# A change to a kernel

A Trainium2 kernel in raw Bass. Each change is traced through the code before it is run; then its result is given, and at the end why.

## The inputs

From the reference program:

~~~python
D_MODEL = 1024
BATCH = 1
SEQ = 512
DEPTH = 1
GRID_W = 64
NA_HEADS = 8
NA_HEAD_DIM = 64
NA_WIDTH = NA_HEADS * NA_HEAD_DIM
WIN_H_MAX = 8
WIN_W = 16
GLA_HEADS = 4
GLA_DK = 64
GLA_DV = 128
GLA_KEY_WIDTH = GLA_HEADS * GLA_DK
GLA_VAL_WIDTH = GLA_HEADS * GLA_DV
GLA_GATE_RANK = 16
GLA_GATE_NORMALIZER = 16.0
GLA_CHUNK = 64
MIX_WIDTH = NA_WIDTH + GLA_VAL_WIDTH
IN_SIZES = (NA_WIDTH, NA_WIDTH, NA_WIDTH, GLA_KEY_WIDTH, GLA_KEY_WIDTH, GLA_VAL_WIDTH, GLA_VAL_WIDTH, GLA_GATE_RANK, GLA_GATE_RANK)
IN_PROJ_WIDTH = sum(IN_SIZES)
N_GROUPS = 4
EXPERTS_PER_GROUP = 8
N_EXPERTS = N_GROUPS * EXPERTS_PER_GROUP
TOP_K_IN_GROUP = 2
D_FF_EXPERT = 512
RMS_EPS = 1e-6
kernel_name = 'hybrid_na_gla_hiermoe_encoder'
_drawn_inputs = setup_inputs
def setup_inputs(seed: int = 0) -> dict:
    key = jax.random.key(seed)
    ks = jax.random.split(key, 20)
    nrm = lambda k, shape, scale: jax.random.normal(k, shape, jnp.float32) * scale
    L = DEPTH
    return {
        'x': nrm(ks[0], (BATCH, SEQ, D_MODEL), 1.0),
        'norm_mix_g': 1.0 + nrm(ks[1], (L, D_MODEL), 0.01),
        'w_in': nrm(ks[2], (L, D_MODEL, IN_PROJ_WIDTH), D_MODEL ** -0.5),
        'w_g2_f': nrm(ks[3], (L, GLA_GATE_RANK, GLA_KEY_WIDTH), GLA_GATE_RANK ** -0.5),
        'b_g_f': nrm(ks[4], (L, GLA_KEY_WIDTH), 0.1),
        'w_g2_b': nrm(ks[5], (L, GLA_GATE_RANK, GLA_KEY_WIDTH), GLA_GATE_RANK ** -0.5),
        'b_g_b': nrm(ks[6], (L, GLA_KEY_WIDTH), 0.1),
        'gla_norm_g': 1.0 + nrm(ks[7], (L, GLA_DV), 0.01),
        'rpb': nrm(ks[8], (L, NA_HEADS, 2 * WIN_H_MAX - 1, 2 * WIN_W - 1), 0.02),
        'w_out': nrm(ks[9], (L, MIX_WIDTH, D_MODEL), MIX_WIDTH ** -0.5),
        'norm_ffn_g': 1.0 + nrm(ks[10], (L, D_MODEL), 0.01),
        'w_grp': nrm(ks[11], (L, D_MODEL, N_GROUPS), D_MODEL ** -0.5),
        'b_grp': nrm(ks[12], (L, N_GROUPS), 0.01),
        'w_exp': nrm(ks[13], (L, D_MODEL, N_EXPERTS), D_MODEL ** -0.5),
        'b_exp': nrm(ks[14], (L, N_EXPERTS), 0.01),
        'w_gate': nrm(ks[15], (L, N_EXPERTS, D_MODEL, D_FF_EXPERT), D_MODEL ** -0.5),
        'w_up': nrm(ks[16], (L, N_EXPERTS, D_MODEL, D_FF_EXPERT), D_MODEL ** -0.5),
        'w_down': nrm(ks[17], (L, N_EXPERTS, D_FF_EXPERT, D_MODEL), D_FF_EXPERT ** -0.5),
        'final_norm_g': 1.0 + nrm(ks[18], (D_MODEL,), 0.01),
    }
def setup_inputs(seed=0):
    import zlib
    import numpy as np
    out = dict(_drawn_inputs(seed))
    spreads = {}
    factors = {'norm_mix_g': 2.865,
     'b_g_f': 2.755,
     'gla_norm_g': 6.659,
     'rpb': 8.0,
     'norm_ffn_g': 3.817,
     'b_grp': 5.223,
     'b_exp': 5.499,
     'final_norm_g': 5.814}
    for name, (base, spread) in spreads.items():
        noise = np.random.default_rng([zlib.crc32(name.encode()), seed]).standard_normal(out[name].shape)
        drawn = base * np.exp(spread * noise) if base else spread * noise
        out[name] = __import__('jax').numpy.asarray(drawn.astype(out[name].dtype))
    for name, factor in factors.items():
        out[name] = (out[name] * factor).astype(out[name].dtype)
    return out
~~~

## The kernel

This version passes the check below. Parts that the changes do not touch are left out, as marked.

~~~python
from contextlib import ExitStack
import concourse.bass as bass
from concourse import mybir
ALU = mybir.AluOpType
ACT = mybir.ActivationFunctionType
AX = mybir.AxisListType
F32 = mybir.dt.float32
BF16 = mybir.dt.bfloat16
U32 = mybir.dt.uint32
I32 = mybir.dt.int32
P = 128
D = 1024
T = 512
TT = T // P
KC = D // P
GRID_W = 64
ROWS = T // GRID_W
WIN_W = 16
NA_HEADS, NA_DIM = 8, 64
PAIRS = NA_HEADS // 2
BLK_W = P // ROWS
BLOCKS = GRID_W // BLK_W
KEY_W = 2 * BLK_W
NKEY = KEY_W * ROWS
KEY_START = [min(max(b * BLK_W - WIN_W // 2, 0), GRID_W - KEY_W) for b in range(BLOCKS)]
BIAS_VAR = [0, 1, 1, 2]
RPB_H, RPB_W = 2 * ROWS - 1, 2 * WIN_W - 1
RPB_RUN = RPB_W * (ROWS - 1) + KEY_W + WIN_W
RPB_PAD = WIN_W
GLA_HEADS, DK, DV = 4, 64, 128
CHUNK = 64
NCH = T // CHUNK
HP = GLA_HEADS // 2
RANK = 16
GROUPS, PER_GROUP = 4, 8
EXPERTS = GROUPS * PER_GROUP
FF = 512
FC = FF // P
SLOTS = 64
RING = 3
EPS = 1e-6
NEG = -1e30
LOWEST = -3e38
UNIT_BANKS = 2
V_BANKS = [6, 7, 0, 1]
POOL_TILES = 2
IN_NQ, IN_NK, IN_NV, IN_GQK, IN_GV, IN_GR, IN_LR = 0, 512, 1024, 1536, 2048, 2560, 3072
def words(kib):
    return int(kib * 256)
def mixer_and_moe(nc, x, rpb, w_in, w_g2, b_g, gla_g, g_mix, w_out, g_ffn, g_ffn_T, w_r, b_r, w_gate, w_up, w_down, g_fin,
                  c_small, c_mask, c_scan, out, limit=SLOTS):
    with ExitStack() as ctx:
        arena = ctx.enter_context(nc.sbuf_tensor("arena", [P, words(207)], F32))
        pbank = [ctx.enter_context(nc.psum_tensor(f"bank{i}", [P, 512], F32)) for i in range(8)]
        upper_b = ctx.enter_context(nc.sbuf_tensor("upper_b", [P, P], BF16))
        ones_b = ctx.enter_context(nc.sbuf_tensor("ones_b", [P, P], BF16))
        both_b = ctx.enter_context(nc.sbuf_tensor("both_b", [P, TT, EXPERTS], BF16))
        rows_out = nc.dram_tensor("rows_out", [EXPERTS * SLOTS, D], F32).ap()
        def sem(name):
            return ctx.enter_context(nc.semaphore(name))
        def at(kib, *shape):
            n = 1
            for s in shape:
                n *= s
            v = arena[:, words(kib):words(kib) + n]
            if len(shape) == 2:
                return v.rearrange("p (a b) -> p a b", b=shape[1])
            if len(shape) == 3:
                return v.rearrange("p (a b c) -> p a b c", b=shape[1], c=shape[2])
            return v
        hT = at(0, KC, T)
        w_buf = [at(16, KC, 512), at(32, KC, 512)]
        bias = at(48, NA_HEADS, 3, NKEY)
# ... lines 74 to 100 left out
        gla_gb = at(163, DV)
        s_prev = at(163, 4, NCH, DV)
        yT = at(163, KC, T)
        gv = at(179, TT, 512)
# ... lines 105 to 120 left out
        def take(n):
            v = small[:, pos[0]:pos[0] + n]
            pos[0] += n
            return v
        ident, upper, causal, iota = take(128), take(128), take(64), take(SLOTS)
        gmix, bg = take(8), take(4)
        b_r_sb = take(GROUPS + EXPERTS)
        gffn = take(KC)
        ssq, root, rstd = take(TT), take(TT), take(TT)
        dec = take(4 * NCH).rearrange("p (m n) -> p m n", m=4)
        oss, oroot, orstd = (take(16).rearrange("p (t h) -> p t h", t=TT) for _ in range(3))
        nmax, psum_, rsum = (take(32).rearrange("p (u h) -> p u h", h=2) for _ in range(3))
# ... lines 133 to 140 left out
        def rtake(*shape):
            n = 1
            for s in shape:
                n *= s
            v = rt[:, rpos[0]:rpos[0] + n]
            rpos[0] += n
            assert rpos[0] <= 768
            if len(shape) == 2:
                v = v.rearrange("p (a b) -> p a b", b=shape[1])
            return v
# ... lines 151 to 186 left out
        xT_done, hT_act, hT_vec = sem("xT_done"), sem("hT_act"), sem("hT_vec")
        unit_done, unit_evicted = sem("unit_done"), sem("unit_evicted")
        gates_done, z_done, abs_done, expa_done = sem("gates_done"), sem("z_done"), sem("abs_done"), sem("expa_done")
        softp_done, g_done, scan_done, d1_done = sem("softp_done"), sem("g_done"), sem("scan_done"), sem("d1_done")
# ... lines 191 to 193 left out
        r_step, rg_done, bias_done = sem("r_step"), sem("rg_done"), sem("bias_done")
        kT_done, k_rows_done, scores_done = sem("kT_done"), sem("k_rows_done"), sem("scores_done")
        st_zero, sb_copied, st_done = sem("st_zero"), sem("sb_copied"), sem("st_done")
        state_done, state_used = sem("state_done"), sem("state_used")
# ... lines 198 to 204 left out
        wo_done, x1_done, sumsq2_done, ms2_done = sem("wo_done"), sem("x1_done"), sem("sumsq2_done"), sem("ms2_done")
# ... lines 206 to 235 left out
        def h2_by_chunk(t):
            return h2[t % 2].rearrange("p (q k) -> p k q", k=KC)
        block = ctx.enter_context(nc.Block())
        groups = [("lr", None, IN_LR), ("gqk", 0, IN_GQK), ("gv", 1, IN_GV), ("gr", 0, IN_GR),
                  ("nq", 1, IN_NQ), ("nk", 0, IN_NK), ("nv", 1, IN_NV)]
        @block.sync
        def _(sp):
            for t in range(TT):
                sp.dma_start(x1[:, t], x_d[t]).then_inc(x_in_sb[t], 16)
                if t == 0:
                    sp.dma_start(small[:, 0:384], c_small).then_inc(small_in, 16)
            sp.dma_start(gmix, g_mix).then_inc(consts_in, 16)
            sp.dma_start(bg, b_g).then_inc(consts_in, 16)
            sp.dma_start(w_lr, win_d[:, :, IN_LR:IN_LR + 2 * RANK]).then_inc(win_in[0], 16)
            sp.dma_start(gE[:, 0], w_g2).then_inc(consts_in, 16)
            for g in (1, 2):
                sp.dma_start(w_buf[groups[g][1]], win_d[:, :, groups[g][2]:groups[g][2] + 512]).then_inc(win_in[g], 16)
            for h in range(NA_HEADS):
                run = bass.AP(rpb.tensor, h * RPB_H * RPB_W, [[1, BLK_W], [RPB_W, ROWS], [1, RPB_RUN]])
                sp.dma_start(rpb_run[:, h], run).then_inc(bias_in, 16)
            sp.dma_start(mask.rearrange("p a b -> p (a b)"), c_mask).then_inc(bias_in, 16)
            sp.dma_start(scan_keep, c_scan).then_inc(late_in, 16)
            sp.dma_start(gla_gb, gla_g.broadcast_to((P, DV))).then_inc(late_in, 16)
            sp.dma_start(b_r_sb, b_r.broadcast_to((P, GROUPS + EXPERTS))).then_inc(late_in, 16)
            for g in range(3, 7):
                sp.wait_ge(unit_done, 1 + 4 * (g - 2))
                sp.dma_start(w_buf[groups[g][1]], win_d[:, :, groups[g][2]:groups[g][2] + 512]).then_inc(win_in[g], 16)
            sp.wait_ge(state_done, NCH - 1)
            sp.dma_start(w_og[0], wout_d[:, KC // 2:3 * KC // 4]).then_inc(wog_in, 16)
            sp.wait_ge(o_done, TT)
            sp.dma_start(w_og[1], wout_d[:, 3 * KC // 4:]).then_inc(wog_in, 16)
            sp.dma_start(g2b, g_ffn.broadcast_to((P, D))).then_inc(g2_in, 16)
            sp.dma_start(wr_sb, w_r).then_inc(g2_in, 16)
            sp.dma_start(gffn, g_ffn_T).then_inc(g2_in, 16)
            def load_rows(src, dst, s, part):
                ks = slice(part * KC // 2, (part + 1) * KC // 2)
                sp.dma_start(dst[:, ks], src[:, ks]).then_inc(wgu_in[s][part], 16)
            def load_g(e, s):
                for part in range(2):
                    load_rows(wg_d[e], wg_sb[s][:, 0], s, part)
            def load_u(e, s):
                for part in range(2):
                    load_rows(wu_d[e], wg_sb[s][:, 1], s, part)
            def load_d(e, s):
                sp.dma_start(wd_sb[s], wd_d[e]).then_inc(wd_in[s], 16)
            sp.wait_ge(unit_done, 25)
            load_g(0, 0)
            load_u(0, 0)
            load_d(0, 0)
            sp.wait_ge(yg_done, GLA_HEADS)
            sp.wait_ge(v_done, 2 * BLOCKS - 1)
            sp.dma_start(w_on, wout_d[:, 0:KC // 2]).then_inc(wout_in, 16)
            sp.wait_ge(pv_done, 4 * PAIRS)
            sp.wait_ge(og_done, 2 * TT)
            load_g(1, 1)
            load_u(1, 1)
            load_d(1, 1)
            load_g(2, 2)
            sp.wait_ge(wo_done, 2 * TT)
            load_u(2, 2)
            sp.wait_ge(lg_done, TT)
            sp.wait_ge(parts_done, TT + 1)
            load_d(2, 2)
            def step(e, c, s):
                for part in range(2):
                    sp.wait_ge(gu_done if part else gu_half_done, c - 2)
                    load_rows(wg_d[e], wg_sb[s][:, 0], s, part)
                    load_rows(wu_d[e], wg_sb[s][:, 1], s, part)
                sp.wait_ge(d_done, c - 2)
                load_d(e, s)
            with sp.Fori(1, EXPERTS // RING) as i:
                for j in range(RING):
                    step(RING * i + j, RING * i + j, j)
            for e in range(EXPERTS // RING * RING, EXPERTS):
                step(e, e, e % RING)
            sp.wait_ge(d_done, EXPERTS - 2)
            sp.dma_start(gfb, g_fin.broadcast_to((P, D))).then_inc(gf_in, 16)
            sp.wait_ge(most_done, 1)
            general = sp.value_load(most[0:1, 0:1], min_val=0, max_val=T)
            with sp.If(general > limit):
                sp.wait_ge(d_done, EXPERTS)
                with sp.Fori(0, EXPERTS) as e:
                    sp.wait_ge(a_acc, TT * 2 * e + 1)
                    sp.dma_start(wg_sb[0][:, 0], wg_d[e]).then_inc(a_w, 16)
                    sp.dma_start(wg_sb[0][:, 1], wu_d[e]).then_inc(a_w, 16)
                    sp.dma_start(wd_sb[0], wd_d[e]).then_inc(a_w, 16)
            for t in range(TT):
                if t < POOL_TILES:
                    sp.wait_ge(res_pool, t + 1)
                else:
                    sp.wait_ge(res_done, t + 1 - POOL_TILES)
                sp.dma_start(out_d[t], res[:, t]).then_inc(out_stored, 16)
            sp.wait_ge(out_stored, 16 * TT)
        @block.tensor
        def _(pe):
            pe.wait_ge(small_in, 16)
            for t in range(TT):
                pe.wait_ge(xs_done, t + 1)
                for k in range(KC):
                    m = pe.transpose(pbank[k][:, t * P:(t + 1) * P], xs[:, t, k * P:(k + 1) * P], ident)
                    if t == TT - 1:
                        m.then_inc(xT_done, 1)
            count = [0]
            def unit(lhs, rhs):
                n = count[0]
                if n >= UNIT_BANKS:
                    pe.wait_ge(unit_evicted, n - UNIT_BANKS + 1)
                for k in range(KC):
                    m = pe.matmul(pbank[n % UNIT_BANKS][:], lhs(k), rhs(k), start=(k == 0), stop=(k == KC - 1))
                m.then_inc(unit_done, 1)
                count[0] += 1
            def weights_stationary(g, m):
                w = w_buf[groups[g][1]]
                unit(lambda k: w[:, k, m * P:(m + 1) * P], lambda k: hT[:, k])
            def tokens_stationary(g, t):
                w = w_buf[groups[g][1]]
                unit(lambda k: hT[:, k, t * P:(t + 1) * P], lambda k: w[:, k])
            pe.wait_ge(win_in[0], 16)
            for k in range(KC):
                j = 32 * (k % 4)
                pe.wait_ge(hT_act if k % 2 else hT_vec, k // 2 + 1)
                m = pe.matmul(pbank[0][j:j + 32], w_lr[:, k], hT[:, k], start=(k < 4), stop=(k >= 4))
            m.then_inc(unit_done, 1)
            count[0] += 1
            pe.wait_ge(win_in[1], 16)
            weights_stationary(1, 0)
            pe.wait_ge(unit_evicted, 1)
            pe.wait_ge(consts_in, 48)
            for m in range(4):
                pe.matmul(pbank[2 + m][:], gE[:, 0, m * P:(m + 1) * P], lr,
                          start=True, stop=True).then_inc(gates_done, 1)
            for m in range(1, 4):
                weights_stationary(1, m)
            for g in (2, 3):
                pe.wait_ge(win_in[g], 16)
                for t in range(TT):
                    tokens_stationary(g, t)
            pe.wait_ge(k_dec_done, 1)
            for m in range(4):
                if m >= 2:
                    pe.wait_ge(k_rows_done, m - 1)
                for t in range(TT):
                    mm = pe.transpose(pbank[6 + m % 2][:, t * P:(t + 1) * P], k_dec[:, m, t * P:(t + 1) * P], ident)
                mm.then_inc(kT_done, 1)
            pe.wait_ge(q_rel_done, 1)
            pe.wait_ge(k_rel_done, 1)
            for d in range(2):
                for n in range(NCH):
                    for hp in range(HP):
                        for par in range(2):
                            rows = slice(64 * par, 64 * par + 64)
                            c = (hp * (NCH // 2) + n // 2) * CHUNK
                            mm = pe.matmul(pbank[2 + 2 * d + par][64 * (n % 2):64 * (n % 2) + 64, c:c + CHUNK],
                                           k_rel[rows, 2 * d + hp, n * CHUNK:(n + 1) * CHUNK],
                                           q_rel[rows, 2 * d + hp, n * CHUNK:(n + 1) * CHUNK], start=True, stop=True)
                mm.then_inc(scores_done, 1)
            pe.wait_ge(win_in[4], 16)
            for s2 in range(4):
                weights_stationary(4, s2)
                if s2 == 0:
                    pe.wait_ge(k_rows_done, 4)
                else:
                    pe.wait_ge(state_used, 8 * s2)
                for s in (2 * s2, 2 * s2 + 1):
                    if s == NCH - 1:
                        continue
                    for d in range(2):
                        n = s if d == 0 else NCH - 1 - s
                        rows = slice(64 * (n % 2), 64 * (n % 2) + 64)
                        for hp in range(HP):
                            for par in range(2):
                                h = 2 * hp + par
                                mm = pe.matmul(
                                    pbank[6 + n % 2][64 * par:64 * par + 64, d * 256 + hp * DV:d * 256 + (hp + 1) * DV],
                                    k_rows[rows, 2 * d + hp, n // 2, par * DK:(par + 1) * DK],
                                    gv[rows, n // 2, h * DV:(h + 1) * DV], start=True, stop=True)
                    mm.then_inc(state_done, 1)
            pe.wait_ge(win_in[5], 16)
            for m in range(4):
                weights_stationary(5, m)
            pe.wait_ge(st_done, 4)
            pe.wait_ge(state_used, 28)
            pe.wait_ge(q_exp_done, 1)
            for t in range(TT):
                for hp in range(HP):
                    for par in range(2):
                        h = 2 * hp + par
                        rows = slice(64 * par, 64 * par + 64)
                        c0 = (t % 2) * 256 + hp * DV
                        bank = pbank[2 + 2 * par + t // 2]
                        pe.matmul(bank[:, c0:c0 + DV], st[:, par * 8 + hp * 4 + t], gv[:, t, h * DV:(h + 1) * DV],
                                  start=True, stop=False)
                        for c in range(2):
                            n = 2 * t + c
                            dirs = [d for d in range(2) if not (d == 0 and n == 0) and not (d == 1 and n == NCH - 1)]
                            for d in dirs:
                                mm = pe.matmul(bank[64 * c:64 * c + 64, c0:c0 + DV],
                                               q_exp[rows, 2 * d + hp, n * CHUNK:(n + 1) * CHUNK],
                                               s_prev[rows, 2 * d + hp, n], start=False, stop=(d == dirs[-1]))
                mm.then_inc(o_done, 1)
            NU = PAIRS * BLOCKS
            def na_scores(i):
                pair, b = divmod(i, BLOCKS)
                if i >= 2:
                    pe.wait_ge(s_added, 2 * (i - 1))
                for par in range(2):
                    rows = slice(64 * par, 64 * par + 64)
                    k0 = KEY_START[b] * ROWS
                    mm = pe.matmul(pbank[2 + 2 * (i % 2) + par][:, 0:NKEY], na_q[rows, pair, b * P:(b + 1) * P],
                                   na_k[rows, pair, k0:k0 + NKEY], start=True, stop=True)
                mm.then_inc(s_done, 1)
            pe.wait_ge(win_in[6], 16)
            for m in range(2):
                weights_stationary(6, m)
            pe.wait_ge(y_done, 16)
            pe.wait_ge(unit_evicted, 21)
            na_scores(0)
            na_scores(1)
            for h in range(GLA_HEADS):
                if h >= 2:
                    pe.wait_ge(yg_evicted, h - 1)
                for t in range(TT):
                    mm = pe.transpose(pbank[6 + h % 2][:, t * P:(t + 1) * P], o_rows[:, t, h * DV:(h + 1) * DV], ident)
                mm.then_inc(yg_done, 1)
            for m in range(2, 4):
                weights_stationary(6, m)
            na_scores(2)
            na_scores(3)
            pe.wait_ge(unit_evicted, 25)
            pe.wait_ge(yg_evicted, GLA_HEADS)
            for i in range(2 * BLOCKS - 1):
                if i >= 4:
                    pe.wait_ge(v_vec if i % 2 else v_act, i // 2 - 1)
                for m in range(PAIRS):
                    mm = pe.transpose(pbank[V_BANKS[i % 4]][:, m * P:(m + 1) * P], vT[:, m, i * 64:i * 64 + P], ident)
                mm.then_inc(v_done, 1)
            pe.wait_ge(v_act, BLOCKS)
            pe.wait_ge(v_vec, BLOCKS - 1)
            def gla_share(n):
                j, part = divmod(n, 2)
                if n == 0:
                    pe.wait_ge(wog_in, 32)
                if j >= 1 and part == 0:
                    pe.wait_ge(og_added, j)
                t, half = divmod(j, 2)
                for k in (2 * part, 2 * part + 1):
                    mm = pe.matmul(pbank[0][:], yT[:, KC // 2 + k, t * P:(t + 1) * P],
                                   w_og[part][:, k % 2, half * 512:(half + 1) * 512], start=(k == 0), stop=(k == KC // 2 - 1))
                if part == 1:
                    mm.then_inc(og_done, 1)
            for i in range(2, NU + 4):
                if 4 <= i < NU:
                    na_scores(i)
                if 4 <= i < NU + 2:
                    gla_share(i - 4)
                if 0 <= i - 2 < NU:
                    u = i - 2
                    pe.wait_ge(exp_done, 2 * (u + 1))
                    if u >= 1:
                        pe.wait_ge(pT_evicted, u)
                    for par in range(2):
                        for c in range(2):
                            a = 2 * par + c
                            mm = pe.transpose(pbank[6][:, a * P:(a + 1) * P],
                                              probs[u % 4][:, par, c * P:(c + 1) * P], ident)
                    mm.then_inc(pT_done, 1)
                if 0 <= i - 3 < NU:
                    u = i - 3
                    pair, b = divmod(u, BLOCKS)
                    pe.wait_ge(pT_evicted, u + 1)
                    if u >= 1:
                        pe.wait_ge(y_scaled, u)
                    v0 = KEY_START[b] * ROWS // 64
                    for par in range(2):
                        h = 2 * pair + par
                        for c in range(2):
                            mm = pe.matmul(pbank[1][:, par * NA_DIM:(par + 1) * NA_DIM], probsT[u % 2][:, 2 * par + c],
                                           na_v[:, v0 + 2 * c, h * NA_DIM:(h + 1) * NA_DIM], start=(c == 0), stop=(c == 1))
                    mm.then_inc(pv_done, 1)
                if i >= 4:
                    u = i - 4
                    pair, b = divmod(u, BLOCKS)
                    pe.wait_ge(y_scaled, u + 1)
                    if b == 0 and pair >= 1:
                        pe.wait_ge(yn_evicted, pair)
                    pe.transpose(pbank[7][:, b * P:(b + 1) * P], y_rows[u % 2], ident).then_inc(yt_done, 1)
                if i >= NU + 2:
                    gla_share(i - 4)
            def out_proj(t, half):
                if t >= 2:
                    pe.wait_ge(x1_done, 2 * (t - 2) + half + 1)
                for k in range(KC // 2):
                    mm = pe.matmul(pbank[2 * (t % 2) + half][:], yT[:, k, t * P:(t + 1) * P],
                                   w_on[:, k, half * 512:(half + 1) * 512], start=(k == 0), stop=(k == KC // 2 - 1))
                mm.then_inc(wo_done, 1)
            def x1_T(t):
                pe.wait_ge(x1_done, 2 * (t + 1))
                if t >= 1:
                    pe.wait_ge(h2T_act, t)
                    pe.wait_ge(h2T_vec, t)
                for k in range(KC):
                    mm = pe.transpose(pbank[4 + k // 4][:, (k % 4) * P:(k % 4 + 1) * P], x1[:, t, k * P:(k + 1) * P], ident)
                mm.then_inc(h2T_done, 1)
            def router(t):
                pe.wait_ge(h2T_act, t + 1)
                pe.wait_ge(h2T_vec, t + 1)
                if t >= 2:
                    pe.wait_ge(lg_evicted, t - 1)
                for k in range(KC):
                    mm = pe.matmul(pbank[6 + t % 2][:, 0:GROUPS + EXPERTS], hT2[t % 2][:, k], wr_sb[:, k],
                                   start=(k == 0), stop=(k == KC - 1))
                mm.then_inc(lg_done, 1)
            pe.wait_ge(yn_evicted, PAIRS)
            pe.wait_ge(wout_in, 16)
            pe.wait_ge(og_added, 2 * TT)
            for t in range(2):
                for half in range(2):
                    out_proj(t, half)
            x1_T(0)
            out_proj(2, 0)
            pe.wait_ge(router_ready, 3)
            router(0)
            x1_T(1)
            out_proj(2, 1)
            out_proj(3, 0)
            router(1)
            x1_T(2)
            out_proj(3, 1)
            router(2)
            x1_T(3)
            router(3)
            def keep_clock(n):
                for _ in range(n):
                    pe.matmul(pbank[3][:, 0:P], ident, ident, start=True, stop=True)
            keep_clock(10)
            pe.wait_ge(both_done, TT)
            for t in range(TT + 1):
                for s in range(min(t + 1, TT)):
                    mm = pe.matmul(pbank[6][:, t * EXPERTS:(t + 1) * EXPERTS], (upper_b if s == t else ones_b)[:],
                                   both_b[:, s], start=(s == 0), stop=(s == min(t, TT - 1)))
            mm.then_inc(rank_mm_done, 1)
            keep_clock(5)
            def pick_rows(s, c):
                pe.wait_ge(picked, c + 1)
                for k in range(KC):
                    for t in range(TT):
                        for i in range(3):
                            mm = pe.matmul(pbank[3][:, k * SLOTS:(k + 1) * SLOTS], h2_part[t][i][:, k], pick[s][:, t],
                                           start=(t == 0 and i == 0), stop=(t == TT - 1 and i == 2))
                mm.then_inc(xt_done, 1)
            def gate_up(s, q, c):
                pe.wait_ge(xt_evicted, c + 1)
                for k in range(KC):
                    if k % (KC // 2) == 0:
                        pe.wait_ge(wgu_in[s][k // (KC // 2)], 32 * q + 32)
                    for half in range(2):
                        mm = pe.matmul(pbank[s][64 * half:64 * half + 64, :].rearrange("p (g f) -> p g f", g=2),
                                       xT[:, k], wg_sb[s][:, :, k, half * 256:(half + 1) * 256],
                                       start=(k == 0), stop=(k == KC - 1))
                    if k == KC // 2 - 1:
                        mm.then_inc(gu_half_done, 1)
                mm.then_inc(gu_done, 1)
            def hidden_T(s, c):
                pe.wait_ge(hid_done, c + 1)
                pe.nop(nofuse=True)
                for cc in range(2):
                    mm = pe.transpose(pbank[4][:, cc * P:(cc + 1) * P], hid[s][:, cc * P:(cc + 1) * P], ident)
                mm.then_inc(ht_done, 1)
            def down(s, q, c):
                pe.wait_ge(ht_evicted, c + 1)
                pe.wait_ge(wd_in[s], 16 * q + 16)
                for kc in range(FC):
                    for half in range(2):
                        mm = pe.matmul(pbank[5 + s][64 * half:64 * half + 64, :], hidT[:, kc % 2, kc // 2],
                                       wd_sb[s][:, kc, half * 512:(half + 1) * 512],
                                       start=(kc == 0), stop=(kc == FC - 1))
                mm.then_inc(d_done, 1)
            pe.wait_ge(parts_done, TT + 1)
            pick_rows(0, 0)
            with pe.Fori(0, (EXPERTS - 2) // RING) as i:
                for s in range(RING):
                    e = RING * i + s
                    gate_up(s, i, e)
                    pick_rows((s + 1) % RING, e + 1)
                    hidden_T(s, e)
                    down(s, i, e)
            for e in (EXPERTS - 2, EXPERTS - 1):
                gate_up(e % RING, e // RING, e)
                if e < EXPERTS - 1:
                    pick_rows((e + 1) % RING, e + 1)
                hidden_T(e % RING, e)
                down(e % RING, e // RING, e)
            pe.wait_ge(most_done, 1)
            general = pe.value_load(most[0:1, 0:1], min_val=0, max_val=T)
            with pe.If(general > limit):
                pe.wait_ge(a_col, 1)
                for t in range(TT):
                    for g in range(2):
                        if 2 * t + g >= 1:
                            pe.wait_ge(a_copied, 2 * t + g)
                        for k in range(4):
                            for i in range(3):
                                mm = pe.matmul(pbank[0][:, k * P:(k + 1) * P], h2_part[t][i][:, 4 * g + k], ident_b,
                                               start=(i == 0), stop=(i == 2))
                        mm.then_inc(a_T, 1)
                pe.wait_ge(a_copied, 2 * TT)
                with pe.Fori(0, EXPERTS) as e:
                    pe.wait_ge(a_w, 48 * e + 48)
                    for t in range(TT):
                        c = TT * e + t
                        for g in range(2):
                            for k in range(KC):
                                mm = pe.matmul(pbank[1 + g][:], g_hT[t][:, k], wg_sb[0][:, g, k],
                                               start=(k == 0), stop=(k == KC - 1))
                        mm.then_inc(a_gu, 1)
                        pe.wait_ge(a_hid, c + 1)
                        pe.nop(nofuse=True)
                        for k in range(FC):
                            mm = pe.transpose(pbank[3][:, k * P:(k + 1) * P], g_hid[:, k * P:(k + 1) * P], ident)
                        mm.then_inc(a_T, 1)
                        pe.wait_ge(a_copied, c + 2 * TT + 1)
                        for half in range(2):
                            for k in range(FC):
                                mm = pe.matmul(pbank[4 + half][:], g_hidT[:, k], wd_sb[0][:, k, half * 512:(half + 1) * 512],
                                               start=(k == 0), stop=(k == FC - 1))
                        mm.then_inc(a_d, 1)
                        pe.wait_ge(a_acc, 2 * c + 3)
        @block.scalar
        def _(act):
            def scaled_copy(dst, src, scale):
                return nc.scalar.activation(dst, src, ACT.Identity, scale=scale)
# ... lines 667 to 672 left out
            for k in range(1, KC, 2):
                act.wait_ge(xT_done, k + 1)
                scaled_copy(hT[:, k], pbank[k][:], gmix[:, k:k + 1]).then_inc(hT_act, 1)
            def gla_q_evict(n, m):
                act.wait_ge(unit_done, n + 1)
                dst = gq[:, m] if m < HP else gk[:, m - HP]
                scaled_copy(dst, pbank[n % 2][:], DK ** -0.5 if m < HP else 1.0).then_inc(unit_evicted, 1)
            def gv_evict(n, t):
                act.wait_ge(unit_done, n + 1)
                nc.scalar.copy(gv[:, t], pbank[n % 2][:]).then_inc(unit_evicted, 1)
            act.wait_ge(sumsq_done, TT)
            act.wait_ge(unit_done, 1)
            nc.scalar.copy(lr, pbank[0][:]).then_inc(unit_evicted, 1)
            gla_q_evict(1, 0)
# ... lines 687 to 713 left out
            for t in range(TT):
                act.wait_ge(unit_done, 10 + t)
                nc.scalar.copy(rg[:, t], pbank[(9 + t) % 2][:])
                nc.scalar.activation(r_exp[:, t], pbank[(9 + t) % 2][:], ACT.Exp, scale=-1.0).then_inc(unit_evicted, 1)
            act.wait_ge(dec_done, 2)
            act.wait_ge(e4_done, 1)
            for m in range(4):
                act.wait_ge(kT_done, m + 1)
                nc.scalar.copy(k_rows[:, m].rearrange("p t j -> p (t j)"), pbank[6 + m % 2][:]).then_inc(k_rows_done, 1)
            act.wait_ge(scores_done, 2)
            act.wait_ge(st_zero, 1)
            for par in range(2):
# ... lines 726 to 729 left out
            for m in range(4):
                act.wait_ge(unit_done, 14 + m)
                nc.scalar.activation(na_q[:, m].rearrange("p (w r) -> p w r", r=ROWS),
                                     pbank[(13 + m) % 2][:].rearrange("p (r w) -> p w r", w=GRID_W),
                                     ACT.Identity, scale=NA_DIM ** -0.5).then_inc(unit_evicted, 1)
            act.wait_ge(k_dec_done, 1)
            for m in range(4):
                act.wait_ge(unit_done, 18 + m)
                nc.scalar.copy(na_k[:, m].rearrange("p (w r) -> p w r", r=ROWS),
                               pbank[(17 + m) % 2][:].rearrange("p (r w) -> p w r", w=GRID_W)).then_inc(unit_evicted, 1)
            def o_slice(t, h):
                hp, par = divmod(h, 2)
                c0 = (t % 2) * 256 + hp * DV
                return pbank[2 + 2 * par + t // 2][:, c0:c0 + DV]
# ... lines 744 to 750 left out
            def vT_evict(m):
                act.wait_ge(unit_done, 22 + m)
                nc.scalar.copy(vT[:, m].rearrange("p (w r) -> p w r", r=ROWS),
                               pbank[(21 + m) % 2][:].rearrange("p (r w) -> p w r", w=GRID_W)).then_inc(unit_evicted, 1)
            def na_exp(i):
                act.wait_ge(nmax_done, i + 1)
                for par in range(2):
                    nc.scalar.activation(probs[i % 4][:, par], probs[i % 4][:, par], ACT.Exp, bias=nmax[:, i, par:par + 1],
                                         accum_out=psum_[:, i, par:par + 1]).then_inc(exp_done, 1)
# ... lines 760 to 772 left out
            NU = PAIRS * BLOCKS
# ... lines 774 to 787 left out
            def square(t):
                act.wait_ge(x1_done, 2 * (t + 1))
                nc.scalar.activation(junk2[t], x1[:, t], ACT.Square, accum_out=ssq2[:, t:t + 1]).then_inc(sumsq2_done, 1)
            def square_root(t):
                act.wait_ge(ms2_done, t + 1)
                nc.scalar.activation(root2[:, t:t + 1], ssq2[:, t:t + 1], ACT.Sqrt).then_inc(root2_done, 1)
            def x1_T_evict(t):
                act.wait_ge(h2T_done, t + 1)
                if t >= 2:
                    act.wait_ge(lg_done, t - 1)
                nc.scalar.copy(hT2[t % 2][:, 0:4].rearrange("p a b -> p (a b)"), pbank[4][:]).then_inc(h2T_act, 1)
            def hi(t):
                act.wait_ge(sumsq2_done, t + 1)
                act.wait_ge(h2_done, t + 1)
                nc.scalar.copy(h2_part[t][0], h2_by_chunk(t)).then_inc(hi_done, 1)
            def mid(t):
                act.wait_ge(rest_done, t + 1)
                nc.scalar.copy(h2_part[t][1], h2_by_chunk(t)).then_inc(mid_done, 1)
# ... lines 806 to 813 left out
            def silu(s, c):
                act.wait_ge(gu_done, c + 1)
                nc.scalar.activation(hid[s], pbank[s][:, 0:256], ACT.Silu).then_inc(sil_done, 1)
            def hidden_T_evict(s, c):
                act.wait_ge(ht_done, c + 1)
                nc.scalar.copy(hidT.rearrange("p c h t -> p (c h t)"), pbank[4][:, 0:256]).then_inc(ht_evicted, 1)
            def rows_store(e, c, s):
                act.wait_ge(y_evicted, c + 1)
                for half in range(2):
                    act.dma_start(rows_out_d[e, half], y_sb[s][64 * half:64 * half + 64]).then_inc(y_stored[s], 16)
# ... lines 824 to 856 left out
        def _(dve):
            def tt(out_, a, b, op):
                return nc.vector.tensor_tensor(out_, a, b, op)
            for t in range(TT):
# ... lines 861 to 864 left out
                dve.wait_ge(rstd_done, t + 1)
                nc.vector.tensor_scalar(xs[:, t], x1[:, t], rstd[:, t:t + 1], None, ALU.mult).then_inc(xs_done, 1)
            dve.wait_ge(small_in, 16)
            dve.wait_ge(consts_in, 48)
            for k in range(0, KC, 2):
                dve.wait_ge(xT_done, k + 1)
                nc.vector.tensor_scalar(hT[:, k], pbank[k][:], gmix[:, k:k + 1], None, ALU.mult).then_inc(hT_vec, 1)
            dve.wait_ge(softp_done, 1)
            nc.vector.scalar_tensor_tensor(gz, gz, 0.0, gd, ALU.min, ALU.subtract).then_inc(g_done, 1)
            dve.wait_ge(g_done, 1)
            dve.wait_ge(late_in, 48)
            for m in range(4):
                src, dst = (gz[:, m], gb[:, m]) if m < 2 else (gz[:, m, ::-1], gb[:, m, ::-1])
                nc.vector.tensor_tensor_scan(dst, scan_keep, src, 0.0, ALU.mult, ALU.add).then_inc(scan_done, 1)
            dve.wait_ge(scan_done, 4)
            gb_n = gb.rearrange("p m (n i) -> p (m n) i", i=CHUNK)
            gd_n = gd.rearrange("p m (n i) -> p (m n) i", i=CHUNK)
            half = 2 * NCH
            def spread(v, d, i):
                return v[:, d * half:(d + 1) * half, i:i + 1].broadcast_to((P, half, CHUNK))
            for d in range(2):
                ref = CHUNK // 2 - 1 if d == 0 else CHUNK // 2
                tt(gd_n[:, d * half:(d + 1) * half], gb_n[:, d * half:(d + 1) * half], spread(gb_n, d, ref),
                   ALU.subtract).then_inc(d1_done, 1)
            def per_dir(v):
                return v.rearrange("p (d m) t -> p d (m t)", d=2)
            def same_dirs(v):
                return v.rearrange("p m t -> p (m t)").unsqueeze(1).broadcast_to((P, 2, HP * T))
# ... lines 893 to 897 left out
            for d in range(2):
                tt(gd_n[:, d * half:(d + 1) * half], spread(gb_n, d, CHUNK - 1 if d == 0 else 0),
                   gb_n[:, d * half:(d + 1) * half], ALU.subtract).then_inc(d3_done, 1)
            dve.wait_ge(e4_done, 1)
            tt(per_dir(q_exp), per_dir(gz), same_dirs(gq), ALU.mult).then_inc(q_exp_done, 1)
            for t in range(TT):
                dve.wait_ge(unit_evicted, 10 + t)
                nc.vector.tensor_scalar(r_exp[:, t], r_exp[:, t], 1.0, None, ALU.add).then_inc(r_step, 1)
                dve.wait_ge(r_step, 3 * t + 1)
                nc.vector.reciprocal(r_exp[:, t], r_exp[:, t]).then_inc(r_step, 1)
# ... lines 908 to 920 left out
            dve.wait_ge(rg_done, TT)
            for s in range(NCH - 1):
                dve.wait_ge(state_done, min(s // 2 * 2 + 2, NCH - 1))
                if s:
                    dve.wait_ge(state_used, 4 * s)
                for d in range(2):
                    n, nxt = (s, s + 1) if d == 0 else (NCH - 1 - s, NCH - 2 - s)
                    for hp in range(HP):
                        m = 2 * d + hp
                        new = pbank[6 + n % 2][:, d * 256 + hp * DV:d * 256 + (hp + 1) * DV]
                        if s == 0:
                            nc.vector.tensor_copy(s_prev[:, m, nxt], new).then_inc(state_used, 1)
                        else:
                            nc.vector.scalar_tensor_tensor(s_prev[:, m, nxt], s_prev[:, m, n], dec[:, m, n:n + 1], new,
                                                           ALU.mult, ALU.add).then_inc(state_used, 1)
# ... lines 936 to 947 left out
            NU = PAIRS * BLOCKS
# ... lines 949 to 953 left out
            for i in range(NU + 5):
# ... lines 955 to 963 left out
                if i < NU:
# ... lines 965 to 971 left out
                    dve.wait_ge(s_added, 2 * (i + 1))
                    nc.vector.tensor_reduce(nmax[:, i], probs[i % 4], AX.X, ALU.max, negate=True).then_inc(nmax_done, 1)
                if 1 <= i <= NU:
                    dve.wait_ge(exp_done, 2 * i)
# ... lines 976 to 985 left out
            def then(ins):
                n_step[0] += 1
                ins.then_inc(route_step, 1)
                dve.wait_ge(route_step, n_step[0])
# ... lines 990 to 1032 left out
            def residual(t):
                for half in range(2):
                    dve.wait_ge(wo_done, 2 * t + half + 1)
                    xv = x1[:, t, half * 512:(half + 1) * 512]
                    tt(xv, xv, pbank[2 * (t % 2) + half][:], ALU.add).then_inc(x1_done, 1)
            def norm2(t):
                dve.wait_ge(sumsq2_done, t + 1)
                nc.vector.tensor_scalar(ssq2[:, t:t + 1], ssq2[:, t:t + 1], 1.0 / D, EPS, ALU.mult, ALU.add).then_inc(ms2_done, 1)
                dve.wait_ge(root2_done, t + 1)
                nc.vector.reciprocal(rstd2[:, t:t + 1], root2[:, t:t + 1]).then_inc(rstd2_done, 1)
                dve.wait_ge(rstd2_done, t + 1)
                if t >= 2:
                    dve.wait_ge(parts_done, t - 1)
                nc.vector.scalar_tensor_tensor(h2[t % 2], x1[:, t], rstd2[:, t:t + 1], g2b, ALU.mult, ALU.mult).then_inc(h2_done, 1)
            def x1_T_evict(t):
                dve.wait_ge(h2T_done, t + 1)
                if t >= 2:
                    dve.wait_ge(lg_done, t - 1)
                nc.vector.tensor_copy(hT2[t % 2][:, 4:8].rearrange("p a b -> p (a b)"), pbank[5][:]).then_inc(h2T_vec, 1)
# ... lines 1052 to 1071 left out
            then(nc.vector.scalar_tensor_tensor(code, cum, 1.0, both_b[:], ALU.add, ALU.mult))
            then(nc.vector.tensor_scalar(code, code, 1.0, None, ALU.subtract))
            def pick_slots(s, e, c):
                nc.vector.tensor_tensor(pick[s], iota.unsqueeze(1).broadcast_to((P, TT, SLOTS)),
                                        code[:, :, bass.ds(e, 1)].broadcast_to((P, TT, SLOTS)), ALU.is_equal).then_inc(picked, 1)
            def slots_and_weights():
# ... lines 1078 to 1087 left out
                dve.wait_ge(cexp_done, 2)
                then(nc.vector.tensor_scalar(eden, eexp, 1.0, None, ALU.add))
                then(tt(eden, eden, gsum, ALU.mult))
                then(nc.vector.reciprocal(comb[:, :, 0:1], eden))
                then(tt(comb[:, :, 1:2], comb[:, :, 0:1], eexp, ALU.mult))
            def rows_T_evict(s, c):
                dve.wait_ge(xt_done, c + 1)
                nc.vector.tensor_copy(xT.rearrange("p k t -> p (k t)"), pbank[3][:]).then_inc(xt_evicted, 1)
            def hidden(s, c):
                dve.wait_ge(sil_done, c + 1)
                tt(hid[s], pbank[s][:, 256:512], hid[s], ALU.mult).then_inc(hid_done, 1)
            def y_evict(s, c, stored):
                dve.wait_ge(d_done, c + 1)
                if stored is not None:
                    dve.wait_ge(y_stored[s], 32 * stored)
                nc.vector.tensor_copy(y_sb[s], pbank[5 + s][:]).then_inc(y_evicted, 1)
# ... lines 1104 to 1107 left out
            for e in range(RING):
# ... lines 1109 to 1111 left out
                rows_T_evict((e + 1) % RING, e + 1)
                y_evict(e, e, None)
            with dve.Fori(1, (EXPERTS - 2) // RING) as i:
                for s in range(RING):
# ... lines 1116 to 1127 left out
            def final_norm(t):
                dve.wait_ge(sumsq3_done, t + 1)
                nc.vector.tensor_scalar(ssq3[:, t:t + 1], ssq3[:, t:t + 1], 1.0 / D, EPS, ALU.mult, ALU.add).then_inc(ms3_done, 1)
                dve.wait_ge(root3_done, t + 1)
                nc.vector.reciprocal(rstd3[:, t:t + 1], root3[:, t:t + 1]).then_inc(rstd3_done, 1)
                dve.wait_ge(rstd3_done, t + 1)
                if t >= POOL_TILES:
                    nc.vector.scalar_tensor_tensor(res[:, t], x2[:, t], rstd3[:, t:t + 1], gfb, ALU.mult,
                                                   ALU.mult).then_inc(res_done, 1)
# ... lines 1137 to 1139 left out
            with dve.If(general > limit):
                nc.vector.tensor_copy(ident_b, ident).then_inc(a_col, 1)
                dve.wait_ge(d_done, EXPERTS)
                for t in range(TT):
                    nc.vector.tensor_scalar(g_cw[:, t], hot[0][:, t], comb[:, t, 0:1], None, ALU.mult).then_inc(a_cw, 1)
                    dve.wait_ge(a_cw, 2 * t + 1)
                    nc.vector.scalar_tensor_tensor(g_cw[:, t], hot[1][:, t], comb[:, t, 1:2], g_cw[:, t], ALU.mult,
# ... lines 1147 to 1180 left out
        def _(pool):
# ... lines 1182 to 1192 left out
            def per_dir(v):
                return v.rearrange("p (d m) t -> p d (m t)", d=2)
# ... lines 1195 to 1201 left out
            for t in range(TT):
                pool.wait_ge(hi_done, t + 1)
                nc.gpsimd.tensor_tensor(h2_by_chunk(t), h2_by_chunk(t), h2_part[t][0], ALU.subtract).then_inc(rest_done, 1)
                pool.wait_ge(mid_done, t + 1)
                ks = slice(0, KC if t < TT - 1 else KC // 2)
                nc.gpsimd.tensor_tensor(h2_part[t][2][:, ks], h2_by_chunk(t)[:, ks], h2_part[t][1][:, ks],
                                        ALU.subtract).then_inc(parts_done, 1)
# ... lines 1209 to 1213 left out
            with pool.If(general < limit + 1):
                for t in range(TT):
                    for k in range(2):
                        nc.gpsimd.indirect_dma_start(got[t][k], None, rows_out,
                                                     bass.IndirectOffsetOnAxis(ap=slot[:, t, k:k + 1], axis=0)
                                                     ).then_inc(gathered[t][k], 16)
# ... lines 1220 to 1240 left out
def kernel(**inputs):
# ... lines 1242 to 1250 left out
    ins = {
# ... lines 1252 to 1254 left out
        "w_g2": np.tile(w_g2, (4, 1)),
# ... lines 1256 to 1268 left out
    for name, v in ins.items():
        v = np.ascontiguousarray(v)
        arrays["in_" + name] = v
        args.append(nc.dram_tensor("in_" + name, v.shape, mybir.dt.from_np(v.dtype), kind="ExternalInput").ap())
    args.append(nc.dram_tensor("out0", (1, T, D), F32, kind="ExternalOutput").ap())
# ... lines 1274 to 1276 left out
~~~

## The check

Each version is built for the chip and then run in the instruction-level simulator with its race detector on. The run must end, and the outputs must be finite and agree with the reference within bounds. A version can fail by a data race, a semaphore race, a deadlock, NaN or inf, wrong values, a read of memory that it has not written, or a refusal by the build. The simulator fills memory that was never written with NaN and refuses most reads of bytes that still belong to an earlier tile.

## Change 1, to the kernel above

~~~diff
--- before.py
+++ after.py
@@ -336,17 +336,20 @@
                     if t == TT - 1:
                         m.then_inc(xT_done, 1)
             count = [0]
-            def unit(lhs, rhs):
+            def unit(lhs, rhs, between=None):
                 n = count[0]
                 if n >= UNIT_BANKS:
                     pe.wait_ge(unit_evicted, n - UNIT_BANKS + 1)
                 for k in range(KC):
                     m = pe.matmul(pbank[n % UNIT_BANKS][:], lhs(k), rhs(k), start=(k == 0), stop=(k == KC - 1))
-                m.then_inc(unit_done, 1)
+                    if k == KC - 1:
+                        m.then_inc(unit_done, 1)
+                    if between is not None:
+                        between(k)
                 count[0] += 1
-            def weights_stationary(g, m):
+            def weights_stationary(g, m, between=None):
                 w = w_buf[groups[g][1]]
-                unit(lambda k: w[:, k, m * P:(m + 1) * P], lambda k: hT[:, k])
+                unit(lambda k: w[:, k, m * P:(m + 1) * P], lambda k: hT[:, k], between)
             def tokens_stationary(g, t):
                 w = w_buf[groups[g][1]]
                 unit(lambda k: hT[:, k, t * P:(t + 1) * P], lambda k: w[:, k])
@@ -379,8 +382,9 @@
                 mm.then_inc(kT_done, 1)
             pe.wait_ge(q_rel_done, 1)
             pe.wait_ge(k_rel_done, 1)
-            for d in range(2):
-                for n in range(NCH):
+            def scores(k):
+                d = k // (KC // 2)
+                for n in range(k * 2 % NCH, k * 2 % NCH + 2):
                     for hp in range(HP):
                         for par in range(2):
                             rows = slice(64 * par, 64 * par + 64)
@@ -388,10 +392,11 @@
                             mm = pe.matmul(pbank[2 + 2 * d + par][64 * (n % 2):64 * (n % 2) + 64, c:c + CHUNK],
                                            k_rel[rows, 2 * d + hp, n * CHUNK:(n + 1) * CHUNK],
                                            q_rel[rows, 2 * d + hp, n * CHUNK:(n + 1) * CHUNK], start=True, stop=True)
-                mm.then_inc(scores_done, 1)
+                if k % (KC // 2) == KC // 2 - 1:
+                    mm.then_inc(scores_done, 1)
             pe.wait_ge(win_in[4], 16)
             for s2 in range(4):
-                weights_stationary(4, s2)
+                weights_stationary(4, s2, scores if s2 == 0 else None)
                 if s2 == 0:
                     pe.wait_ge(k_rows_done, 4)
                 else:
@@ -548,6 +553,9 @@
             pe.wait_ge(yn_evicted, PAIRS)
             pe.wait_ge(wout_in, 16)
             pe.wait_ge(og_added, 2 * TT)
+            def keep_clock(n):
+                for _ in range(n):
+                    pe.matmul(pbank[3][:, 0:P], ident, ident, start=True, stop=True)
             for t in range(2):
                 for half in range(2):
                     out_proj(t, half)
@@ -562,11 +570,10 @@
             x1_T(2)
             out_proj(3, 1)
             router(2)
+            keep_clock(4)
             x1_T(3)
+            keep_clock(4)
             router(3)
-            def keep_clock(n):
-                for _ in range(n):
-                    pe.matmul(pbank[3][:, 0:P], ident, ident, start=True, stop=True)
             keep_clock(10)
             pe.wait_ge(both_done, TT)
             for t in range(TT + 1):
~~~

### Trace

1. The diff, hunk by hunk.
   - `unit` gains `between`. `unit_done` is still incremented on the k = 7 matmul, and `between(k)` runs after each k. Banks 0/1.
   - `weights_stationary` passes `between` through.
   - The scores loop becomes `scores(k)`, touching banks 2 to 5, `k_rel`, `q_rel` and `scores_done`.
   - `weights_stationary(4, 0, scores)` runs it inside the first nq unit, after `win_in[4]`.
   - `keep_clock` is defined earlier. It writes `pbank[3][:, 0:P]` and reads `ident`.
   - `keep_clock(4)` is added after `router(2)` and again after `x1_T(3)`. The later `keep_clock(10)` stays.

2. Coverage of `scores(k)`. `d = k // 4`, and n runs over `k*2 % 8` and the next value.
   - k = 0: d 0, n 0,1. k = 3: d 0, n 6,7. k = 4: d 1, n 0,1. k = 7: d 1, n 6,7.
   - All 16 (d, n) pairs appear once, in the old order.
   - The increment falls at k = 3 and k = 7, on the last matmul of n = 7, hp = 1, par = 1. `scores_done` reaches 1 and then 2 at the same points in the work.
   - `mm`, `rows` and `c` are local to the function. The printed PE block has no other use of the name `scores`.

3. Which unit hosts it? lr is 0, gqk 1–4, gv 5–8, gr 9–12, so nq m = 0 is n = 13 in bank 1.
   - Its accumulation stays open while scores matmuls issue with `start=True` in banks 2 + 2d + par, that is 2 to 5.
   - Could such a start clear bank 1's bits? The Trainium skill's PSUM page says a first matmul clears bits only over the bank holding its output, times the quadrants written. Bank 1 is untouched.
   - Within banks 2–5 each product is single-shot (start and stop) and clears bits, not data, so earlier score columns survive.
   - Each of those banks receives only one `par`, so only one row tile. The operands are those of the old loop.

4. Can the moved scores deadlock? They now sit behind `win_in[4] >= 16` and `unit_evicted >= 12`.
   - `win_in[4]` is loaded after SP passes `unit_done` 9 (g = 4: 1 + 4·2). PE has issued 13 units by then, and earlier SP waits are satisfied similarly (5 for g = 3).
   - The 12 evictions: the kT loop at m = 3 waits `k_rows_done >= 2`. ACT increments that only after its gr loop, whose four trips finish `unit_evicted` at 13.
   - The eviction wait is therefore already met before scores begin. No cycle closes here.

5. Does any consumer rely on the old order? `unit_done` = 14 used to follow all scores; now `scores(7)` comes after it.
   - The waiter on 14 is ACT's nq eviction (`14 + m`), which stands after `act.wait_ge(scores_done, 2)`.
   - SP's remaining thresholds are 13 and 17. Value 13 preceded scores before too, and 17 comes from unit 16, behind `scores(7)`.
   - `state_done` still follows everything. `unit_evicted` 14 comes from ACT after `scores_done` 2.
   - Unit 14 uses bank 0 and waits `unit_evicted` 13, already met. Unit 15 waits 14, which ACT produces after scores, both already issued.
   - Score banks 2–5 previously held gate outputs. The `q_rel_done` and `k_rel_done` waits remain before the unit. This half closes.

6. Operands of the new `keep_clock` calls. `ident` is covered by the PE's opening `small_in` wait. The function is defined before its first use. Matmul `[128,128]` into PSUM is the shape of the existing calls. Legality closes; the remaining matter is bank 3.

7. Who owns bank 3 there? `out_proj(t, half)` writes `pbank[2 * (t % 2) + half]`, so t = 1, half = 1 and t = 3, half = 1 both use bank 3.
   - `out_proj(3, 1)` waits `x1_done >= 2*(3-2)+1+1 = 4`, writes all 512 columns, and brings `wo_done` to 8 (order of completions: 0,0; 0,1; 1,0; 1,1; 2,0; 2,1; 3,0; 3,1).
   - The reader is DVE `residual(3)`, half 1: `dve.wait_ge(wo_done, 8)`, then `tt(xv, xv, pbank[3][:], ALU.add)` incrementing `x1_done` to 8.

8. Is the first `keep_clock(4)` ordered after that read? PE order is `out_proj(3, 1)`, `router(2)`, `keep_clock(4)`, `x1_T(3)`.
   - The wait that covers the read is `pe.wait_ge(x1_done, 2 * (t + 1))` = 8, inside `x1_T(3)`, after the new call. `keep_clock` has no wait of its own.
   - `router(2)` waits `h2T_act >= 3`, `h2T_vec >= 3` and `lg_evicted >= 1`. The first two come from evictions of `x1_T(2)`, which itself needed only `x1_done` 6.
   - `x1_T(2)` is issued before `out_proj(3, 1)`, so `h2T_done` 3 is available without `residual(3)`. No printed wait makes those evictions follow the bank 3 read.

9. Could DVE's own order supply the edge? It would if the DVE calls run `residual(3)` before `x1_T_evict(2)`. The lines that call these functions (1052–1071) are left out, so that order is not established.
   - Either order is free of deadlock, because `out_proj(3, 1)` depends on neither.
   - One hint: a filler just before `x1_T(3)` fills a stall only if `x1_T(3)` still waits. Its `h2T_act`/`h2T_vec` >= 3 are already met by `router(2)`, leaving `x1_done` 8. That is the case in which the read is still pending.

10. Effect if unordered. The first `keep_clock` matmul overwrites columns 0:128 of bank 3 with the identity product, while `residual(3)` may still be reading the last out-projection sums. The PSUM page warns that a TensorE write and a VectorE access on the same bank and quadrant collide. A late read would also put identity values in x1 rows of tile 3, columns 512–639. The race detector would report the unordered write against the read first.

11. The second `keep_clock(4)` follows `x1_T(3)`, which waited `x1_done` 8, so bank 3 has been drained by then. `keep_clock(10)` and `pick_rows` come later still on PE. These close.

12. Weighing. The scores interleave holds up on banks, counts and waits. The first `keep_clock(4)` moves a bank 3 write ahead of the only printed wait that protects `residual(3)`'s read; an unseen DVE order could still rescue it. On the printed lines the forecast is a data race on PSUM bank 3, with wrong values as its consequence.

Verdict before the run: it fails with a data race (chance of passing: 36 in 100).

### Result

The version failed with a data race.

~~~text
PsumBankConflict: PSUM bank conflict (core 0): DVE READ(bank3) and the earlier PE WRITE(bank3) both use PSUM bank 3, partitions 0-31, and nothing orders them: the earlier instruction is PE instruction #780 and engine DVE is only synchronized with PE instructions through #768.
Prior Instruction I-1214 :  PE Matmult out=[dt.float32@bank3_set:[[512, 128], [1, 128]]] in=[dt.float32@arena_set+40960:[[52992, 128], [1, 128]], dt.float32@arena_set+40960:[[52992, 128], [1, 128]]] start_tensor_calc=True stop_tensor_calc=True tile_size=(128, 128) tile_position=(0, 0) 
Current Instruction I-3169 : DVE TensorTensor wait:S[wo_done]>=8 out=[dt.float32@arena_set+40448:[[52992, 128], [1, 512]]] in=[dt.float32@arena_set+40448:[[52992, 128], [1, 512]], dt.float32@bank3_set:[[512, 128], [1, 512]]] op=AluOpType.add  update:S[x1_done]++1
~~~

## Trying a fix

Step 8's fault: I-1214 (PE #780) is a `keep_clock` matmul; I-3169 is `residual(3)`, half 1, `wo_done` 8 to `x1_done` 8. A wait would remove the filler's purpose, so it needs a drained bank: bank 0, whose last out-projection read, in `residual(2)`, is covered by `x1_T(2)`'s wait for `x1_done` 6.

~~~diff
--- before.py
+++ after.py
@@ -556,5 +556,5 @@
             def keep_clock(n):
                 for _ in range(n):
-                    pe.matmul(pbank[3][:, 0:P], ident, ident, start=True, stop=True)
+                    pe.matmul(pbank[0][:, 0:P], ident, ident, start=True, stop=True)
             for t in range(2):
                 for half in range(2):
~~~

All `keep_clock` calls then write bank 0, whose last `gla_share` product is covered by the wait on `og_added` 8. `gate_up(0, ...)` comes later on PE and restarts both halves of the bank with `start=True` before `silu` and `hidden` read it. No semaphore count changes. The remaining risk is a left-out access to bank 0 during routing, or a second fault in the moved scores; both look unlikely. Chance of passing: 90 in 100.

The patched version passed the check.

The run found no conflict with the fillers in bank 0, and no second fault behind the first; the patched version was not run on a chip. The lines that increment `og_added` are left out, so that 8 covers the last read of a `gla_share` product in bank 0 is inferred from the waits on `og_added` that `gla_share` makes before it restarts that bank; the later out-projection reads of bank 0 are covered by `x1_T(2)`'s wait for `x1_done` 6. The patch cures the fault: bank 3 keeps its sums until `residual(3)` reads them, with no wait added. A PE wait for `x1_done` 8 before the first filler would also order the read, but would hold the filler back.

## Why change 1 failed

The Trainium skill's PSUM page decides: a TensorE write and a VectorE read of one bank and quadrant must be ordered. Before the change, the bank 3 fillers stood only after `x1_T(3)`, whose wait covers the read. A chip would be exposed to a `PSUM_COLLISION`, or to an identity product added into `x1` (not run).

The trace in hindsight. The forecast was right, with the right cause. Step 8 decided it, and the numbers in steps 7 and 8 recount correctly.

Step 5 is false in "SP's remaining thresholds are 13 and 17": `sp.wait_ge(unit_done, 25)` remains as well. It too comes after `scores(7)`, so the conclusion holds.

Step 9 left the DVE order open, because it rests on left-out lines, and guessed from the filler's place that the read was still pending. The message settles that doubt: no DVE order rescued the write. The trace named no second fault, and the patched version passed with the scores interleave unchanged.

To carry over. When a matmul, a filler included, is moved earlier on the PE queue, find the earlier reads of its output's bank and quadrants by other engines. Check that a wait which orders those reads, directly or through other semaphores, stands before the matmul and not only after it.
